# A change to a kernel

A Trainium2 kernel in raw Bass. Each change is traced through the code before it is run; then its result is given, and at the end why.

## The inputs

From the reference program:

~~~python
D_MODEL = 1024
BATCH = 1
SEQ = 256
DEPTH = 2
CHUNK = 64
Q_BLOCK = 128
HEAD_DIM = 64
N_HEADS_TOTAL = D_MODEL // HEAD_DIM
N_HEADS_B = N_HEADS_TOTAL // 4
N_HEADS_A = (N_HEADS_TOTAL - N_HEADS_B) // 2
N_HEADS_C = N_HEADS_TOTAL - N_HEADS_A - N_HEADS_B
DIFF_QK_DIM = HEAD_DIM // 2
DIFF_V_DIM = HEAD_DIM
WIDTH_A = N_HEADS_A * HEAD_DIM
WIDTH_B = N_HEADS_B * DIFF_V_DIM
WIDTH_C = N_HEADS_C * HEAD_DIM
B_QK_WIDTH = N_HEADS_B * 2 * DIFF_QK_DIM
D_MIX = WIDTH_A + WIDTH_B + WIDTH_C
IN_COLS = 3 * WIDTH_A + 2 * B_QK_WIDTH + WIDTH_B + 3 * WIDTH_C
LEFT_CHUNKS = 8
BAND = (LEFT_CHUNKS + 1) * CHUNK
REL_CLIP = 128
D_FF = 2816
NORM_EPS = 1e-6
NEG_INF = -1e30
FFN_RESIDUAL_WEIGHT = 0.5
MEM_LEN = 256
NSA_HEADS = 8
NSA_GROUPS = 2
NSA_HEAD_DIM = 64
CMP_BLOCK = 32
CMP_STRIDE = 16
CMP_HIDDEN = 4 * NSA_HEAD_DIM
SEL_BLOCK = 64
N_SEL = 16
WINDOW = 512
NSA_QBLOCK = 64
FORCE_SCORE = 1e4
GLA_HEADS = 4
GLA_HEAD_DK = 64
GLA_HEAD_DV = 128
GLA_RANK = 16
GLA_TAU = 16.0
def setup_inputs(seed=0):
    out = dict(first_inputs(seed))
    for name, value in second_inputs(seed + 1).items():
        if name != "x":
            out[name + "_2"] = value
    return out
def setup_inputs(seed=0):
    import zlib
    import numpy as np
    out = dict(_drawn_inputs(seed))
    spreads = {}
    factors = {'diff_lambda_q1': 3.687,
     'diff_lambda_k1': 8.0,
     'mem_2': 2.956,
     'ln_mix_2': 8.0,
     'b_merge_2': 8.0,
     'nsa_q_norm_2': 8.0,
     'nsa_k_norm_2': 8.0,
     'cmp_pe_2': 30.772,
     'gla_b_gate_2': 8.0,
     'gla_norm_2': 8.0,
     'mem_norm_2': 8.0,
     'mem_w_kv_2': 2.824,
     'mem_q_norm_2': 8.0,
     'mem_k_norm_2': 8.0,
     'ln_mlp_2': 5.934}
    for name, (base, spread) in spreads.items():
        noise = np.random.default_rng([zlib.crc32(name.encode()), seed]).standard_normal(out[name].shape)
        drawn = base * np.exp(spread * noise) if base else spread * noise
        out[name] = jnp.asarray(drawn.astype(out[name].dtype))
    for name, factor in factors.items():
        out[name] = (out[name] * factor).astype(out[name].dtype)
    return out
~~~

## The kernel

This version passes the check below. Parts that the changes do not touch are left out, as marked.

~~~python
import math
from collections import Counter
from contextlib import ExitStack
from dataclasses import dataclass
from typing import Any
import numpy as np
import concourse.bass as bass
from concourse import mybir
F32 = mybir.dt.float32
F32R = mybir.dt.float32r
BF16 = mybir.dt.bfloat16
I32 = mybir.dt.int32
# ... lines 13 to 16 left out
S = 256
MT = S // P
D = 1024
KD = D // P
L = 2
# ... lines 22 to 24 left out
PIECE = 1024
HEAD = P + 3 * L * KD
RING = 7
RING_HI = 5
FIRST_HALVES = 3
AHEAD = 4
D_FF = 2816
FFN_STRIPS = D_FF // 256
# ... lines 33 to 37 left out
FFN_PIECES = FFN_STRIPS * 6
PIECES1 = 2 * FFN_PIECES + COLS1 // 512 * 4 + KD
MLP_STRIPS = 4096 // 512
N_CMP = 15
PIECES2 = 2 * 4 + 13 * 4 + 12 + KD + MLP_STRIPS * 8
PIECES = L * (PIECES1 + PIECES2)
LEVELS = (128, 64, 32, 16, 8, 4, 2, 1)
SCORE, TURNED, OUT = (4, 5), 6, 7
# ... lines 46 to 48 left out
VALUE_COL = {"stick": [768, 896, 2048], "band": [2176, 2304, 2432]}
# ... lines 50 to 69 left out
def mix1_order():
# ... lines 71 to 74 left out
    for piece in pieces:
# ... lines 76 to 80 left out
        for step in MIX1_STEPS.get(piece, "").split():
            what, at = step.split(":")
            if what in ("take", "norm", "row"):
                order.append((what, int(at)))
            elif what == "qk":
                order.append((what, KINDS[at]))
            else:
                order.append((what, KINDS[at[0]], int(at[1])))
# ... lines 89 to 149 left out
class Memory:
# ... lines 151 to 154 left out
    lo: Any
    x: Any
    h_hi: Any
    h_lo: Any
# ... lines 159 to 176 left out
SEMAPHORES = (
    "hi", "lo", "half_hi", "half_lo", "used", "rows", "quarter",
# ... lines 179 to 199 left out
def memory(nc, T, stack):
    def sb(name, shape, dtype=F32):
        return stack.enter_context(nc.sbuf_tensor(name, list(shape), dtype))
    with nc.sbuf_tensor("raw", [P, RING, PIECE], F32) as raw:
        pass
    lo = sb("lo", [P, RING, PIECE], F32R)
    return Memory(
        nc=nc, T=T, raw=raw, lo=lo,
        h_hi=sb("h_hi", [P, KD, S], F32R),
        h_lo=sb("h_lo", [P, KD, S], F32R),
        hi=sb("hi", [P, RING_HI, PIECE], F32R),
# ... lines 211 to 224 left out
class Views:
    def __init__(self, M):
        big, special, extra, consts, small = M.big, M.special, M.extra, M.consts, M.small
        at = [0]
        def cell(n):
            at[0] += n
            assert at[0] <= 500, at
            return small[:, at[0] - n:at[0]]
        self.ident = consts[:, 0:P]
        self.pre1 = consts[:, P:HEAD].rearrange("p (l i k) -> p l i k", l=L, i=3)
# ... lines 235 to 259 left out
        self.pre2 = special[:, 5600:5648].rearrange("p (l i k) -> p l i k", l=L, i=3)
# ... lines 261 to 281 left out
        self.soft2 = [big[:, at:at + 1024].rearrange("p (b c) -> p b c", b=2) for at in (1024, 4096)]
# ... lines 283 to 309 left out
        self.w1 = [[a[:, at:at + 1024] for a, at in places] for places in (
# ... lines 311 to 317 left out
        self.decays = [big[:, at:at + 1024].rearrange("p (l t) -> p l t", l=4) for at in (4688, 5712)]
# ... lines 319 to 367 left out
def sp_program(M, V, sem, landed):
    sp, T = M.nc.sync, M.T
    n = Counter()
    def piece():
# ... lines 372 to 376 left out
        used = slice(0, 2 * half_width(c))
# ... lines 378 to 393 left out
        load(V.band, T["band"][layer])
        if layer == 0:
            load(V.mem_rows, T["mem"].rearrange("b (m p) d -> p (b m) d", p=P), "mem_rows")
    def second_mixer(layer):
        if layer == 0:
            sp.wait_ge(sem["xlo"], 8 * 3 * L)
            load(V.masks_flat, T["masks"], "masks")
        else:
            sp.wait_ge(sem["x"], 4 * (3 * L + 2 * layer - 1))
        for target, name in ((V.w2, "w2"), (V.w_gate, "w_gate"), (V.pe_rows, "pe"), (V.b_gate, "b_gate")):
            load(target, T[name][layer])
        load(V.gla_gain, T["gla_gain"][layer].rearrange("(p o) -> p o", o=1))
        load(V.mem_gain, T["mem_gain"][layer])
        for target, name in ((V.b_merge, "b_merge"), (V.gain12, "gain12")):
            load(target, T[name][layer].partition_broadcast(P))
        load(V.cmp_gain, T["cmp_gain"][layer].partition_broadcast(32))
        load(V.mem_turned, T["mem_turned"], "mem_in")
    def first_stage():
        n["piece"] += 1
        for i in range(2):
            sp.dma_start(V.first[i], T["first"][i]).then_inc(sem[f"first{i}"], 16)
        piece()
        sp.dma_start(V.x_turned, T["x_turned"]).then_inc(sem["x_turned"], 16)
        for _ in range(2):
            piece()
        for m in range(MT):
            if m:
                sp.wait_ge(sem["used"], 1)
                sp.wait_ge(sem["xlo"], 4)
            piece()
            sp.dma_start(M.x[:, m, :], T["x"].rearrange("b (m p) d -> p (b m) d", p=P)[:, m, :]).then_inc(
                sem[f"x_in{m}"], 16)
        load(M.consts[:, HEAD:], T["consts"][:, HEAD:], "const")
        load(V.pre2, T["pre2"].rearrange("l p i k -> p l i k"), "pre2")
        sp.wait_ge(sem["cells"], 1)
        for m in range(MT):
            load(V.pos_i[:, m:m + 1], T["positions"].rearrange("b (p o) -> p (b o)", o=1)[m * P:m * P + P, :], "rot")
        ends = T["positions"].rearrange("b (n t) -> (b n) t", t=16)
        for g in range(2):
            sp.dma_start(V.pos_i[16 * g:16 * g + 15, 2:3], ends[1:16, 15:16],
                         allow_slow_non_contiguous=True).then_inc(sem["rot"], 16)
        load(V.inv_freq, T["consts"][:, HEAD + 848:HEAD + 856], "rot")
    for layer in range(L):
        if layer == 0:
            first_stage()
        else:
            for _ in range(8):
                piece()
        first_mixer(layer)
        while n["piece"] < layer * PIECES1 + PIECES1 - FFN_PIECES + 8:
            piece()
        if layer == L - 1:
            second_mixer(0)
        while n["piece"] < (layer + 1) * PIECES1:
            piece()
    for layer in range(L):
        while n["piece"] < L * PIECES1 + layer * PIECES2 + 8:
            piece()
        for kv in range(2):
            if kv:
                sp.wait_ge(sem["z_nk"], layer + 1)
            for i, target in enumerate(V.w1[kv]):
                piece()
                sp.dma_start(target, T["w1"][layer, kv, i]).then_inc(sem[f"w1_{kv}"], 16)
        while n["piece"] < L * PIECES1 + (layer + 1) * PIECES2 - 8 * MLP_STRIPS + 8:
            piece()
        if layer + 1 < L:
            second_mixer(layer + 1)
        while n["piece"] < L * PIECES1 + (layer + 1) * PIECES2:
            piece()
def halves_before(s):
    gated = L * 2 * FFN_STRIPS
    return s if s < gated else gated + 2 * (s - gated)
def half_width(c):
    at = (c - L * PIECES1) % PIECES2 if c >= L * PIECES1 else 0
    z3 = 4 * STRIPS2.index("z3")
    return WIDTH_Z3 if z3 <= at < z3 + 4 else PIECE // 2
def in_mixer(c):
    block, at = divmod(c, PIECES1) if c < L * PIECES1 else divmod(c - L * PIECES1, PIECES2)
    if c < L * PIECES1:
# ... lines 474 to 483 stand in the diff
    pool = M.nc.gpsimd
    for c in range(FIRST_HALVES):
        for i in range(2):
            w = slice(512 * i, 512 * i + 512)
            raw = M.raw[:, c, w] if c else V.first_weights[i]
            pool.wait_ge(sem["hi" if i else "half_hi"], c + 1)
            pool.tensor_tensor(M.lo[:, c, w], raw, f32(M.hi[:, c, w]), ALU.subtract).then_inc(
                sem["lo"] if i else sem["half_lo"], 1)
    quarters = 0
    for c in range(FIRST_HALVES, PIECES):
        slot, slot_hi = c % RING, c % RING_HI
        pool.wait_ge(sem["hi"], c + 1)
        if by_halves(c):
            for i in range(2):
                w = slice(512 * i, 512 * i + 512)
                pool.tensor_tensor(M.lo[:, slot, w], M.raw[:, slot, w], f32(M.hi[:, slot_hi, w]),
                                   ALU.subtract).then_inc(sem["lo"] if i else sem["half_lo"], 1)
            continue
        parts = 4 if in_mixer(c) else 1
        if parts == 4:
            pool.wait_ge(sem["lo"], c)
        for i in range(parts):
            whole = 2 * half_width(c)
            w = slice(i * whole // parts, (i + 1) * whole // parts)
            t = pool.tensor_tensor(M.lo[:, slot, w], M.raw[:, slot, w], f32(M.hi[:, slot_hi, w]), ALU.subtract)
            if i == parts - 1:
                t.then_inc(sem["lo"], 1)
            elif c < L * PIECES1:
                t.then_inc(sem["quarter"], 1)
                quarters += 1
                pool.wait_ge(sem["quarter"], quarters)
def pe_program(M, V, sem):
    pe, psum, hi, lo = M.nc.tensor, M.psum, M.hi, M.lo
    h_hi, h_lo, y_hi, y_lo, soft, qT, kT = M.h_hi, M.h_lo, M.y_hi, M.y_lo, M.soft, M.qT, M.kT
    n = Counter()
    free = {0: None, 1: None, "turned": None, "out": None, "idle": None}
    def nxt(name, k=1):
        n[name] += k
        return n[name]
    def wait_free(bank):
        if free[bank]:
            pe.wait_ge(sem[free[bank][0]], free[bank][1])
    def product(out, lhs_hi, lhs_lo, rhs_hi, rhs_lo, start, stop):
# ... lines 527 to 539 stand in the diff
                t = product(psum[:, bank + m, 0:cols], a_hi[:, k, m * P:m * P + P], a_lo[:, k, m * P:m * P + P],
                            hi[:, slot_hi, w], lo[:, slot, w], k == 0, k == KD - 1)
        t.then_inc(sem["used"], 1)
    def turned_strip_piece(c, j, bank):
        pe.wait_ge(sem["lo"], c + 1)
        slot, slot_hi = c % RING, c % RING_HI
        for i in range(2):
            k = 2 * j + i
            for block in range(4):
                w = slice(512 * i + P * block, 512 * i + P * block + P)
                out = psum[:, bank + block // 2, block % 2 * S:block % 2 * S + S]
                pe.matmul(out, hi[:, slot_hi, w], h_hi[:, k, :], start=k == 0 and block % 2 == 0, stop=False,
                          skip_group_check=True)
                pe.matmul(out, hi[:, slot_hi, w], h_lo[:, k, :], start=False, stop=False, skip_group_check=True)
                t = pe.matmul(out, lo[:, slot, w], h_hi[:, k, :], start=False, stop=k == KD - 1, skip_group_check=True)
        t.then_inc(sem["used"], 1)
    def rows_tile(c, m, kt, a_hi, a_lo, banks, start, stop, between=lambda: None):
        slot, slot_hi = c % RING, c % RING_HI
        for i in range(2):
            if i:
                between()
            w = slice(i * 512, i * 512 + 512)
            t = product(psum[:, banks[m] + i, :], a_hi[:, kt, m * P:m * P + P], a_lo[:, kt, m * P:m * P + P],
# ... lines 563 to 584 stand in the diff
        t = rows_tile(c, m, kt, a_hi, a_lo, banks, False, stop, lambda: None if m else wait_right(c))
        if m:
            t.then_inc(sem["used"], 1)
        elif stop:
            t.then_inc(sem["f"], 1)
    def last_rows(c, kts, a_hi, a_lo, banks, turn, ylo={}):
        for m in range(MT):
            for i, kt in enumerate(kts):
                if m and i == len(kts) - 1 and turn:
                    turn()
                if m == 0 and i in ylo:
                    pe.wait_ge(sem["ylo"], ylo[i])
                half_rows(c + i, m, kt, a_hi, a_lo, banks, i == len(kts) - 1)
    def turned_tile(src, m, pairs, banks, ready, until):
        f = n["feats"]
        for pair in pairs:
            if ready and pair % 2 == 0:
                pe.wait_ge(sem[ready], until + 2 * m + pair // 2 + 1)
            if m:
                pe.wait_ge(sem["xlo"], 8 * f + pair + 1)
            for i in range(2):
                k = 2 * pair + i
                t = pe.transpose(psum[:, banks[pair], i * P:i * P + P], src[:, m, k * P:k * P + P], V.ident)
            t.then_inc(sem["xt"], 1)
    def enter(src, banks, ready, until, c, tile_piece, pair_of):
        f = n["feats"]
        for m in range(MT):
            for j in range(4):
                if m == 0:
                    wait_left(c + j)
                pe.wait_ge(sem["xlo"], 8 * f + 4 * m + pair_of(j) + 1)
                t = tile_piece(c + j, m, j)
                if m:
                    t.then_inc(sem["used"], 1)
                elif j > 1:
                    turned_tile(src, 1, range(2 * j - 4, 2 * j - 2), banks, ready, until)
        n["feats"] += 1
    def strip_tile(c, m, j):
        slot, slot_hi = c % RING, c % RING_HI
        for i in range(2):
            if i and m == 0:
                wait_right(c)
            k, w = 2 * j + i, slice(i * 512, i * 512 + 512)
            t = product(psum[:, m, :], h_hi[:, k, m * P:m * P + P], h_lo[:, k, m * P:m * P + P],
                        hi[:, slot_hi, w], lo[:, slot, w], k == 0, k == KD - 1)
        return t
    def turn_x(banks):
        stage = n["stage"]
        turned_tile(M.x, 0, range(4), banks, "x", 4 * (stage - 1))
    def enter_stage(c, banks):
        stage = n["stage"]
        n["stage"] += 1
        enter(M.x, banks, "x", 4 * (stage - 1), c, strip_tile, lambda j: j)
    def first_stage():
        def multiply_zeros(times):
            for _ in range(times):
                pe.matmul(psum[:, OUT, 0:P], M.big[:, 0:P], M.big[:, 0:P], start=True, stop=True)
        def first_piece():
            for k in range(2):
                w = slice(512 * k, 512 * k + 512)
                pe.wait_ge(sem["hi" if k else "half_hi"], 1)
                pe.wait_ge(sem["xhi"], k + 1)
                for m in range(MT):
                    pe.matmul(psum[:, m, :], h_hi[:, k, m * P:m * P + P], hi[:, 0, w], start=k == 0, stop=False)
                pe.wait_ge(sem["xlo"], k + 1)
                for m in range(MT):
                    pe.matmul(psum[:, m, :], h_lo[:, k, m * P:m * P + P], hi[:, 0, w], start=False, stop=False)
            for k in range(2):
                pe.wait_ge(sem["lo" if k else "half_lo"], 1)
                for m in range(MT):
                    t = pe.matmul(psum[:, m, :], h_hi[:, k, m * P:m * P + P], lo[:, 0, 512 * k:512 * k + 512],
                                  start=False, stop=False)
            t.then_inc(sem["used"], 1)
        def high_first(c, j, bank):
            slot, slot_hi = c % RING, c % RING_HI
            parts = [(2 * j + i, m, slice(512 * i, 512 * i + 512)) for i in range(2) for m in range(MT)]
            pe.wait_ge(sem["hi"], c + 1)
            for k, m, w in parts:
                if c == j and m == 0:
                    pe.wait_ge(sem["xhi"], k + 1)
                pe.matmul(psum[:, bank + m, :], h_hi[:, k, m * P:m * P + P], hi[:, slot_hi, w], start=k == 0, stop=False)
            for k, m, w in parts:
                if c == j and m == 0:
                    pe.wait_ge(sem["xlo"], k + 1)
                pe.matmul(psum[:, bank + m, :], h_lo[:, k, m * P:m * P + P], hi[:, slot_hi, w], start=False, stop=False)
            for k, m, w in parts:
                if c < FIRST_HALVES and k == 2 * j:
                    pe.wait_ge(sem["half_lo"], c + 1)
                else:
                    pe.wait_ge(sem["lo"], c + 1)
                t = pe.matmul(psum[:, bank + m, :], h_hi[:, k, m * P:m * P + P], lo[:, slot, w], start=False,
# ... lines 676 to 685 left out
    def feed_forward(c, strips, gated, n0, turn_next, begun=False):
        kts = 2 if gated else 4
        def project(c, s):
# ... lines 689 to 691 left out
            for j in range(4):
                strip_piece(c + j, j, h_hi, h_lo, 2 if second else 0)
# ... lines 694 to 710 left out
        def columns(m, i, half, stop=False):
            kt, w = order[i], slice(512 * half, 512 * half + 512)
            toks = slice(m * P, m * P + P)
            return product(psum[:, 4 + 2 * m + half, :], y_hi[:, kt, toks], y_lo[:, kt, toks], hi[:, (c + i) % RING_HI, w],
                           lo[:, (c + i) % RING, w], False, stop)
        if gated:
            pe.wait_ge(sem["ylo"], done - 1)
            for i in range(2):
                pe.wait_ge(sem["lo"], c + i + 1)
# ... lines 720 to 723 left out
            pe.wait_ge(sem["lo"], c + 4)
# ... lines 725 to 736 left out
        else:
# ... lines 738 to 741 left out
            for half in range(2):
                w = slice(512 * half, 512 * half + 512)
                for i, kt in enumerate(order):
                    t = product(psum[:, 6 + half, :], y_hi[:, kt, P:S], y_lo[:, kt, P:S], hi[:, (c + i) % RING_HI, w],
                                lo[:, (c + i) % RING, w], False, i == 3)
# ... lines 747 to 765 left out
    def causal_outs(first, v, col, start, at=(0, 1, 2)):
        for i in range(2):
            pe.wait_ge(sem["pt"], nxt("pt"))
        for block, toks in ((0, slice(0, P)), (1, slice(P, S)), (2, slice(P, S))):
            for g in range(2):
                t = pe.matmul(psum[64 * g:64 * g + 64, OUT, col + toks.start:col + toks.stop], v[g][:, block // 2, :],
                              soft[:, (first + g) % 2, 1, at[block] * P:at[block] * P + P], start=start and block < 2,
# ... lines 773 to 788 left out
    def mix1(layer, c0, turn_next):
        turned_qk = {}
        def diff_score(first, strip):
# ... lines 792 to 795 left out
            for m, (at, keys) in enumerate(DIFF_AT):
                for row in range(4):
                    r = slice(32 * row, 32 * row + 32)
                    bank = diff_banks(strip)[row // 2][row % 2]
                    t = pe.matmul(psum[:, bank, at:at + keys], qT[r, first // 2, m * P:m * P + P],
# ... lines 801 to 804 left out
        def diff_turn(h):
            pe.wait_ge(sem["prob"], nxt("prob", MT))
            wait_free("turned")
            for m, (at, keys) in enumerate(DIFF_AT):
                for col in range(0, keys, P):
                    t = pe.transpose(psum[:, TURNED, at + col:at + col + P], V.diff_soft[h % 2][m][:, 0, col:col + P],
# ... lines 811 to 856 left out
        def head_outs(kind, u):
            wait_free("out")
            at = VALUE_COL[kind][u // 2]
            causal_outs(0, [V.z1[:, :, at + 64 * g:at + 64 * g + 64] for g in range(2)], S * (u // 2 % 2), True,
                        (0, 2, 1) if kind == "stick" else (0, 1, 2))
            free["out"] = ("y1lo", nxt("y1lo"))
        for step in mix1_order():
            what = step[0]
            if what == "strip":
# ... lines 866 to 873 left out
                elif i:
                    strip_piece(c0 + 4 * i + j, j, h_hi, h_lo, 2 * (i % 2))
# ... lines 876 to 937 left out
    def mix2(layer, c0, turn_next):
# ... lines 939 to 974 left out
        def gla_score(hp, u, strip):
# ... lines 976 to 978 left out
            banks = idle_banks(strip) if part else SCORE
# ... lines 980 to 988 left out
            for hh, i in order:
# ... lines 990 to 1005 left out
                t = pe.matmul(psum[:, banks[hh], i * P:i * P + P], lhsT, rhs, start=True, stop=True,
# ... lines 1007 to 1129 left out
        for step in mix2_order():
            what = step[0]
            if what == "strip":
# ... lines 1133 to 1139 left out
                a_hi, a_lo = (y_hi, y_lo) if name in ("mk", "mv") else (h_hi, h_lo)
                if name == "mk" and j == 0:
                    pe.wait_ge(sem["par"], 16 * (9 * L + 9 * (layer + 1)))
                if i:
                    strip_piece(piece[step], j, a_hi, a_lo, 2 * (i % 2), layer if name == "mk" else None)
# ... lines 1145 to 1159 left out
                free["out"] = ("z_cmp", layer + 1)
            elif what == "windows":
                kv = step[1]
                pe.wait_ge(sem["doubled"], layer + 1)
                pe.wait_ge(sem["mlo"], 4 * layer + 2)
                wait_free(kv)
                for g in range(2):
                    for m in range(MT):
                        col = ((m * 2 + kv) * 2 + g) * 128
                        t = pe.transpose(psum[:, SCORE[kv], g * S + m * P:g * S + m * P + P],
                                         V.doubled[:, col:col + 128], V.ident)
                t.then_inc(sem["wt"], 1)
                free[kv] = ("wsum", nxt("wsum"))
            elif what == "mem" and step[1] == 8:
                pe.wait_ge(sem["z_mq"], layer + 1)
                pe.wait_ge(sem["gains"], layer + 1)
                turn_qk("mem_q")
                ready_qk["mem"] = n["qk"]
            elif what == "mem" and step[1] == 4:
                pe.wait_ge(sem["mkey"], layer + 1)
                turn_qk("mem_k")
            elif what == "mem_unit":
                t = step[1]
                if t < 4:
                    mem_score(t)
                if 0 <= t - 1 < 4:
                    turn_blocks((t - 1) % 2, [0, S, P, S + P])
                if 0 <= t - 2 < 4:
                    mem_out(t - 2)
            elif what == "gla":
                gla_step(step[1])
            elif what == "decay" and step[2] == 3:
                n["eb"] += 2
            elif what == "gla_unit":
                hp, m = step[1:]
                if m:
                    gla_out(hp, m - 1)
                if m < MT:
                    for u in (2 * m, 2 * m + 1):
                        gla_score(hp, u, strip_now)
            elif what == "nsa":
                nsa_step(step[1])
            elif what == "nsa_unit":
                t = step[1]
                if t in (0, 1, 3):
                    nsa_score(t)
                if t % 2 == 0 and t >= 4:
                    nsa_outs(t - 3)
                    if t + 1 < NSA_UNITS:
                        nsa_score(t + 1)
                if 0 <= t - 1 < NSA_UNITS:
                    nsa_turn(t - 1)
            elif what == "rows":
                b, i = step[1:]
                second, right = lambda: None, lambda m: None
                if b == 2 and i == 0:
                    wait_free("idle")
                    free["idle"] = None
                    evicted(len(names))
                    second = lambda: evicted(len(names) + 1)
                if b == 0 and i == 0:
                    pe.wait_ge(sem["branch"], 6 * layer + 1)
                    second = lambda: pe.wait_ge(sem["branch"], 6 * layer + 3)
                    right = lambda m: pe.wait_ge(sem["branch"], 6 * layer + 2 * m + 2)
                if b == 1 and i == 0:
                    for bank in (0, 1, "turned", "out"):
                        wait_free(bank)
                kt = Y2_TILE[b] + i
                pe.wait_ge(sem["y2lo"], 10 * layer + Y2_EVENT[kt])
                rows(piece[step], kt, y_hi, y_lo, ROWS2[b], i == 0, i == 3, second, right)
            elif what == "last_branch":
                kt = Y2_TILE[1] + 2
                pe.wait_ge(sem["y2lo"], 10 * layer + Y2_EVENT[kt + 1])
                for i in range(2):
                    half_rows(last_c + i, 0, kt + i, y_hi, y_lo, ROWS2[1], i == 1)
                half_rows(last_c, 1, kt, y_hi, y_lo, ROWS2[1], False)
                pe.wait_ge(sem["branch"], 6 * layer + 6)
                rows_tile(last_c + 1, 1, kt + 1, y_hi, y_lo, ROWS2[1], False, True,
                          lambda: turned_tile(V.merged, 0, range(2), (0, 1, 2, 3), "merged", 4 * layer)
                          ).then_inc(sem["used"], 1)
                c = last_c + 2
                turned_tile(V.merged, 0, range(2, 4), (0, 1, 2, 3), "merged", 4 * layer)
                enter(V.merged, (0, 1, 2, 3), "merged", 4 * layer, c,
                      lambda cc, m, j: rows_tile(cc, m, j, h_hi, h_lo, (4, 6), j == 0, False), lambda j: j // 2)
                pe.wait_ge(sem["xlo"], 8 * n["feats"])
                last_rows(c + 4, range(4, KD), h_hi, h_lo, (4, 6), turn_next)
                c += KD
        return c
    low, high = (2, 3, 4, 5), (4, 5, 6, 7)
    turn_low, turn_high = lambda: turn_x(low), lambda: turn_x(high)
    c = 0
    first_stage()
    for layer in range(L):
        if layer:
            enter_stage(c, low)
        c = feed_forward(c, FFN_STRIPS, True, 2 * layer * FFN_STRIPS, turn_low, layer == 0)
        pe.wait_ge(sem["const"], 16)
        enter_stage(c, low)
        c = mix1(layer, c, turn_high)
        enter_stage(c, high)
        c = feed_forward(c, FFN_STRIPS, True, (2 * layer + 1) * FFN_STRIPS, turn_low)
    for layer in range(L):
        enter_stage(c, low)
        c = mix2(layer, c, turn_low)
        enter_stage(c, low)
        c = feed_forward(c, MLP_STRIPS, False, 4 * FFN_STRIPS + layer * MLP_STRIPS, turn_low if layer < L - 1 else None)
    assert c == PIECES
def act_program(M, V, sem, landed):
    act, psum, T = M.nc.scalar, M.psum, M.T
    y_hi, soft = M.y_hi, M.soft
    n = Counter()
    pturn = {0: None, 1: None}
    def nxt(name, k=1):
        n[name] += k
        return n[name]
    def own(instruction):
        instruction.then_inc(sem["act"], 1)
        act.wait_ge(sem["act"], nxt("act"))
    def load(target, source, name="par", **how):
        act.dma_start(target, source, **how).then_inc(sem[name], 16)
    def exp_and_ln():
        act.preload_act_table_set("natural_log_exp_and_others")
    def round_piece(c):
        if c >= PIECES or c < n["rounded"]:
            return
        n["rounded"] = c + 1
        slot, slot_hi = c % RING, c % RING_HI
        act.wait_ge(landed[slot], 16 * (c // RING + (slot > 0)))
        if c >= RING_HI:
            act.wait_ge(sem["used"], c - RING_HI + 1)
        used = slice(0, 2 * half_width(c))
        act.activation(M.hi[:, slot_hi, used], M.raw[:, slot, used], ACT.Copy).then_inc(sem["hi"], 1)
    def rsqrt(cells, spare=None):
        v, t, y = cells
        act.wait_ge(sem["var"], nxt("var"))
        own(act.activation(t, spare[2] if spare else v, ACT.Ln))
        if spare:
            act.activation(y, t, ACT.Exp, scale=-0.5)
            y = spare[0]
        act.activation(y, t, ACT.Exp, scale=-0.5).then_inc(sem["guess"], 1)
        return nxt("rstd")
    def feature_tile(gain, out_hi, banks, m):
        toks = slice(m * P, m * P + P)
        for pair, bank in enumerate(banks):
            act.wait_ge(sem["xt"], 8 * (n["feats"] - 1) + 4 * m + pair + 1)
            for i in range(2):
                k = 2 * pair + i
                t = act.activation(out_hi[:, k, toks], psum[:, bank, i * P:i * P + P], ACT.Copy,
                                   scale=1.0 if gain is None else gain[:, k:k + 1])
            t.then_inc(sem["xhi"], 1)
        n["feats"] += m
    def features(gain, out_hi, banks, between=None, squares=None):
        for m in range(MT):
            feature_tile(gain, out_hi, banks, m)
            if m == 0 and between:
                between()
        for m in range(MT if squares else 0):
            squares(m)
    def x_features(gain, banks, between=None):
        stage = n["stage"]
        n["stage"] += 1
        def squares(m):
            act.wait_ge(sem["x"], 4 * stage - 2 + 2 * m)
            t = act.activation(V.work_sq[:, m, :], M.x[:, m, :], ACT.Square, accum_out=V.x_cells[0][:, m:m + 1])
            if m:
                t.then_inc(sem["ss"], 1)
        features(gain, M.h_hi, banks, between, squares)
# ... lines 1327 to 1337 left out
    def halves_squares(bank):
        left, right = V.f_left, V.f_right
# ... lines 1340 to 1344 left out
        act.activation(V.work_sq[:, 0, 512:D], psum[:, bank + 1, :], ACT.Square, accum_out=right).then_inc(sem["fss"], 1)
        act.wait_ge(sem["fss"], nxt("fss"))
        t, y = (a[:, 0:1] for a in V.f_cells[2:4])
        own(act.activation(t, right, ACT.Ln, scale=1.0 / D, bias=left))
        act.activation(y, t, ACT.Exp, scale=-0.5).then_inc(sem["fguess"], 1)
    def last_rows(c, n_kt, bank, norm, by_halves=False):
        round_piece(c + AHEAD)
        f = nxt("f")
        if by_halves:
# ... lines 1354 to 1439 left out
    def mix1(layer, c0, rstd):
# ... lines 1441 to 1449 left out
        def diff_exponentials(strip):
            done = nxt("mn", 4 * MT) - 4 * MT
            for head, banks in enumerate(diff_banks(strip)):
                for j in range(2):
                    for m, (at, keys) in enumerate(DIFF_AT):
# ... lines 1455 to 1457 left out
                        t = act.activation(psum[:, banks[1], at:at + keys] if j else prob, prob, ACT.Exp, scale=-1.0,
# ... lines 1459 to 1517 left out
    def mix2(layer, c0, rstd):
# ... lines 1519 to 1565 left out
        for step in mix2_order():
# ... lines 1567 to 1667 left out
            elif what == "last_branch":
                rest = last_rows(last_c, 2, 0, False)
                c = last_c + 2
                features(None, M.h_hi, (0, 1, 2, 3), rest)
# ... lines 1672 to 1697 left out
    def first_stage(gain):
# ... lines 1699 to 1701 left out
        def high(pair):
            for i in range(2):
                k = 2 * pair + i
                act.activation(M.h_hi[:, k, :], V.x_pairs[pair][:, i * S:i * S + S], ACT.Copy,
# ... lines 1706 to 1750 left out
    for layer in range(L):
# ... lines 1752 to 1761 left out
    for layer in range(L):
# ... lines 1763 to 1765 left out
        c, rest = feed_forward(c, MLP_STRIPS, False, 4 * FFN_STRIPS + layer * MLP_STRIPS, rstd)
    assert c == PIECES
    rows_out = T["out"].rearrange("b (m p) d -> p (b m) d", p=P)
    for m, w, done in ((0, slice(0, D), 2), (1, slice(0, 512), 3), (1, slice(512, D), 4)):
        act.wait_ge(sem["x"], 4 * (L * 5 - 1) + done)
        act.dma_start(rows_out[:, m, w], M.x[:, m, w]).then_inc(sem["stored"], 16)
    act.wait_ge(sem["stored"], 48)
def dve_program(M, V, sem):
# ... lines 1774 to 1809 left out
    def feature_tile(gain, out_hi, out_lo, banks, m):
        toks = slice(m * P, m * P + P)
        for pair, bank in enumerate(banks):
# ... lines 1813 to 1823 left out
    def features(gain, out_hi, out_lo, banks, between=None):
        for m in range(MT):
            feature_tile(gain, out_hi, out_lo, banks, m)
            if m == 0 and between:
                between()
    def x_features(gain, banks, between=None):
        features(gain, M.h_hi, M.h_lo, banks, between)
        dve.wait_ge(sem["ss"], nxt("ss"))
        return root(V.x_cells, D)
    def first_features(gain, banks):
        for pair, bank in enumerate(banks):
            dve.wait_ge(sem[("first0", "first1", "x_turned", "x_turned")[pair]], 16)
            own(dve.tensor_copy(psum[:, bank, :], V.x_pairs[pair]))
            for i in range(2):
                k = 2 * pair + i
                dve.wait_ge(sem["xhi"], nxt("xhi"))
                dve.scalar_tensor_tensor(M.h_lo[:, k, :], psum[:, bank, i * S:i * S + S], gain[:, k:k + 1],
                                         f32(M.h_hi[:, k, :]), ALU.mult, ALU.subtract).then_inc(sem["xlo"], 1)
# ... lines 1842 to 1865 left out
    def add_norm(gain, bank, by_halves=False):
        if by_halves:
# ... lines 1868 to 1972 left out
    def mix1(layer, c0, rstd):
# ... lines 1974 to 1976 left out
        def score(kind, u):
            if kind == "stick":
                n["score"] += 2
            elif kind == "diff":
                dve.wait_ge(sem["score"], nxt("score"))
                for head, banks in enumerate(diff_banks(strip_now)):
                    for m, (at, keys) in enumerate(DIFF_AT):
                        table = V.alibi[:, u + head, (1 - m) * P:(1 - m) * P + keys]
                        wait_used(prob_used, 2 * head + m)
                        for j, bank in enumerate(banks):
                            dve.tensor_tensor_reduce(V.diff_soft[head][m][:, 0, S * j:S * j + keys], psum[:, bank, at:at + keys],
# ... lines 1988 to 1992 left out
        def finish(kind, u):
# ... lines 1994 to 1996 left out
            elif kind == "diff":
                dve.wait_ge(sem["exp"], nxt("exp"))
                head, bank = u % 2, diff_banks(strip_now)[u % 2][1]
                for m, (at, keys) in enumerate(DIFF_AT):
# ... lines 2001 to 2008 left out
                    dve.scalar_tensor_tensor(prob, psum[:, bank, at:at + keys], ratio, prob, ALU.mult,
# ... lines 2010 to 2018 left out
        def turn(kind, u):
            slot = u % 2
            if kind == "diff":
                dve.wait_ge(sem["pturn"], nxt("pturn", MT))
                for m, (at, keys) in enumerate(DIFF_AT):
# ... lines 2024 to 2026 left out
                    dve.tensor_copy(V.diff_soft[u % 2][m][:, 1, 0:keys],
                                    psum[:, TURNED, at:at + keys]).then_inc(sem["pt"], 1)
# ... lines 2029 to 2101 left out
    def mix2(layer, c0, rstd):
# ... lines 2103 to 2338 left out
        def nsa_unit(t):
# ... lines 2340 to 2360 left out
            elif t < NSA_UNITS:
                j, b, g = (t - 1) // 4, (t - 1) // 2 % 2, (t - 1) % 2
                at = (1 + b) * 8 + 2 * j + g
                normalise(t % 2, SEG, [V.gates[:, m, at:at + 1] for m in range(MT)])
# ... lines 2365 to 2385 left out
        for step in mix2_order():
# ... lines 2387 to 2464 left out
            elif what == "last_branch":
# ... lines 2466 to 2471 left out
                features(None, M.h_hi, M.h_lo, (0, 1, 2, 3), second_tile)
# ... lines 2473 to 2518 left out
    def query_gain(layer, s):
        if s == 6:
            dve.wait_ge(sem["par"], 16 * (9 * L + 9 * (layer + 1)))
# ... lines 2522 to 2532 left out
    for layer in range(L):
# ... lines 2534 to 2542 left out
        c, rest = feed_forward(c, FFN_STRIPS, True, (2 * layer + 1) * FFN_STRIPS, rstd, V.post[2],
                               (lambda s: query_gain(0, s - 2)) if layer == L - 1 else None)
    dve.wait_ge(sem["pre2"], 16)
    for layer in range(L):
# ... lines 2547 to 2549 left out
        c, rest = feed_forward(c, MLP_STRIPS, False, 4 * FFN_STRIPS + layer * MLP_STRIPS, rstd, None,
                               (lambda s: query_gain(1, s)) if layer + 1 < L else None, layer == L - 1)
# ... lines 2552 to 2557 left out
        sem = {name: stack.enter_context(nc.semaphore("s_" + name)) for name in SEMAPHORES}
# ... lines 2559 to 2564 left out
def pieces_of(w, cols):
    K, N = w.shape
    per = PIECE // cols
    a = w.reshape(K // P // per, per, P, N // cols, cols)
    return a.transpose(3, 0, 2, 1, 4).reshape(-1, P, PIECE)
def narrow_pieces(w):
    pairs = w.reshape(KD // 2, 2, P, WIDTH_Z3).transpose(0, 2, 1, 3).reshape(-1, P, 2 * WIDTH_Z3)
    return np.pad(pairs, ((0, 0), (0, 0), (0, PIECE - 2 * WIDTH_Z3)))
def ffn_pieces(up, down, strips, rows_per):
    u = up.reshape(strips, 4, P, PIECE)
    d = down.reshape(strips, rows_per, P, PIECE)
# ... lines 2576 to 2582 left out
def stream_of(a):
    parts = []
    for l in range(L):
# ... lines 2586 to 2594 left out
    for l in range(L):
# ... lines 2596 to 2612 left out
        parts += [laid["rows", 1][2:], pieces_of(a["w_out_2"][l], 1024),
                  ffn_pieces(pieces_of(a["w_up_2"][l], 512), pieces_of(a["w_down_2"][l], 1024), MLP_STRIPS, 4)]
# ... lines 2615 to 2617 left out
def shape_constants():
# ... lines 2619 to 2644 left out
    lam = [0.8 - 0.6 * math.exp(-0.3 * l) for l in range(L)]
# ... lines 2646 to 2649 left out
def kernel(**inputs):
# ... lines 2651 to 2657 left out
    at = np.arange(S)[None, :] - np.arange(P)[:, None] + 127
    stream = stream_of(a)
    x_turned = a["x"][0].T.reshape(KD // 2, 2, P, S).transpose(0, 2, 1, 3).reshape(KD // 2, P, 2 * S)
    arrays = {
# ... lines 2662 to 2671 left out
        "band": np.ascontiguousarray(band[:, :, at].transpose(0, 2, 1, 3)),
        "pre2": np.stack([by_tile(a[n]) for n in ("ln_mix_2", "ln_mlp_2", "mem_norm_2")], 2),
        "w1": np.stack([np.stack([pieces_of(w, 256) for w in a["cmp_w1_2"][l]]) for l in range(L)]),
        "w2": np.ascontiguousarray(a["cmp_w2_2"].reshape(L, 2, 2, P, 64).transpose(0, 3, 1, 2, 4)),
        "w_gate": a["gla_w_gate_2"],
        "pe": np.ascontiguousarray(a["cmp_pe_2"].reshape(L, 2, 16, P).transpose(0, 3, 1, 2)),
        "b_gate": by_tile(a["gla_b_gate_2"]),
        "b_merge": a["b_merge_2"].reshape(L, -1),
# ... lines 2680 to 2693 left out
~~~

## The check

Each version is built for the chip and then run in the instruction-level simulator with its race detector on. The run must end, and the outputs must be finite and agree with the reference within bounds. A version can fail by a data race, a semaphore race, a deadlock, NaN or inf, wrong values, a read of memory that it has not written, or a refusal by the build. The simulator fills memory that was never written with NaN and refuses most reads of bytes that still belong to an earlier tile.

## Change 1, to the kernel above

~~~diff
--- before.py
+++ after.py
@@ -474,10 +474,7 @@
         return FFN_PIECES + 6 <= at < PIECES1 - FFN_PIECES - 4
     return 12 <= at < PIECES2 - 8 * MLP_STRIPS - KD - 4
 def by_halves(c):
-    if c < L * PIECES1:
-        return c % PIECES1 in (FFN_PIECES + 3, PIECES1 - FFN_PIECES + 3) or c > PIECES1 and c % PIECES1 == 3
-    at = (c - L * PIECES1) % PIECES2
-    return at in (3, PIECES2 - 8 * MLP_STRIPS - 1, PIECES2 - 8 * MLP_STRIPS + 3)
+    return c >= FIRST_HALVES and not in_mixer(c) and half_width(c) == PIECE // 2
 def halves_until(c):
     return FIRST_HALVES + sum(by_halves(i) for i in range(FIRST_HALVES, c + 1))
 def pool_program(M, V, sem):
@@ -527,13 +524,23 @@
         pe.matmul(out, lhs_hi, rhs_hi, start=start, stop=False)
         pe.matmul(out, lhs_hi, rhs_lo, start=False, stop=False)
         return pe.matmul(out, lhs_lo, rhs_hi, start=False, stop=stop)
+    def wait_left(c):
+        if by_halves(c):
+            pe.wait_ge(sem["half_lo"], halves_until(c))
+        else:
+            pe.wait_ge(sem["lo"], c + 1)
+    def wait_right(c):
+        if by_halves(c):
+            pe.wait_ge(sem["lo"], c + 1)
     def strip_piece(c, j, a_hi, a_lo, bank, memory=None):
-        pe.wait_ge(sem["lo"], c + 1)
+        wait_left(c)
         slot, slot_hi = c % RING, c % RING_HI
         cols = half_width(c)
         if memory is not None:
             pe.wait_ge(sem["mlo"], 4 * memory + j + 1)
         for i in range(2):
+            if i:
+                wait_right(c)
             k = 2 * j + i
             for m in range(MT):
                 w = slice(i * cols, i * cols + cols)
@@ -563,22 +570,18 @@
                         hi[:, slot_hi, w], lo[:, slot, w], start, stop)
         return t
     def rows(c, kt, a_hi, a_lo, banks, start, stop=False, second=lambda: None, right=lambda m: None):
-        pe.wait_ge(sem["lo"], c + 1)
+        def right_half(m):
+            if m == 0:
+                wait_right(c)
+            right(m)
+        wait_left(c)
         for m in range(MT):
             if m:
                 second()
-            t = rows_tile(c, m, kt, a_hi, a_lo, banks, start, stop, lambda: right(m))
+            t = rows_tile(c, m, kt, a_hi, a_lo, banks, start, stop, lambda: right_half(m))
             if stop and m == 0:
                 t.then_inc(sem["rows"], 1)
         t.then_inc(sem["used"], 1)
-    def wait_left(c):
-        if by_halves(c):
-            pe.wait_ge(sem["half_lo"], halves_until(c))
-        else:
-            pe.wait_ge(sem["lo"], c + 1)
-    def wait_right(c):
-        if by_halves(c):
-            pe.wait_ge(sem["lo"], c + 1)
     def half_rows(c, m, kt, a_hi, a_lo, banks, stop):
         if m == 0:
             wait_left(c)
~~~

### Trace

1. The diff, hunk by hunk.
 - `by_halves(c)`: was a short list of pieces. Becomes `c >= FIRST_HALVES and not in_mixer(c) and half_width(c) == PIECE // 2`. Touches the Pool loop over `M.lo`, the counts on `half_lo`, and `halves_until`.
 - `wait_left` and `wait_right` are moved above `strip_piece`, bodies unchanged.
 - `strip_piece`: its `lo` wait of c + 1 becomes `wait_left(c)`, with `wait_right(c)` before i = 1.
 - `rows`: its `lo` wait becomes `wait_left(c)`. `right_half(m)` calls `wait_right(c)` at m = 0 and then the caller's `right(m)`.
 - The old definitions of the two waits are removed. No buffer, bank or shape changes.

2. Sizes. FFN_STRIPS = 11 and FFN_PIECES = 66. MLP_STRIPS = 8. PIECES2 = 8 + 52 + 12 + 8 + 64 = 144. In a block of the second kind, `in_mixer` ends with `12 <= at < PIECES2 - 8 * MLP_STRIPS - KD - 4`, which is 12 <= at < 68. The old list there was at in (3, 79, 83). The new set is at 0..11 and 68..143, less any z3 piece. The z3 strip lies among the projection strips, before at = 60, so it does not affect 68..143.

3. Pool side. For c >= 3 with `by_halves(c)` true, Pool does columns 0:512 and increments `half_lo`, then columns 512:1024 and increments `lo`. Each piece still raises `lo` once, so the value c + 1 stays the full-piece count. `half_lo` gets 3 from the first loop and then one per split piece. `halves_until(c)` is 3 plus the split pieces up to and including c. For c = 3: at 3 is outside the mixer and `half_width` gives 512, so the value is 4. Pool's fourth increment of `half_lo` is that of piece 3. The counts match by the same function on both sides.

4. Could Pool overwrite a `lo` slot too early, now that it works in halves? Pool first waits for `hi` >= c + 1, and ACT's rounding waits for `used` >= c - 4. The last user of that `lo` slot was c - 7, covered by that value. Both halves come after the one wait. Closed.

5. `strip_piece`. At i = 0 it reads columns 0:cols. With `by_halves` true, cols = 512, which is exactly the half that `half_lo` covers. At i = 1 `wait_right` demands `lo` >= c + 1. With `by_halves` false, `wait_left` demands the full `lo`. For z3 pieces cols differs from 512, but the third term of `by_halves` keeps those whole. Closed by `half_width(c) == PIECE // 2`.

6. `rows`. At m = 0, `rows_tile` calls `between()` before i = 1, and that reaches `wait_right(c)`. At m = 1 the whole piece has been waited for. The caller's `right(m)` still runs for both m. Closed.

7. Name order: `wait_left` stands before its users, in the same enclosing function. All captured names exist. Closed.

8. Now the readers that the diff leaves alone, since the set of split pieces grew under them.
 - `turned_strip_piece`: waits for `lo` >= c + 1. Safe.
 - `first_piece`, `high_first`: below FIRST_HALVES they use `half_lo` at c + 1 and `lo`, unchanged. For piece 3 the other branch waits for `lo` >= 4. Safe.
 - Gated `feed_forward`: prints `pe.wait_ge(sem["lo"], c + i + 1)` and `c + 4`. Both are full waits. The wait lines of the ungated branch are left out.
 - `half_rows`: `wait_left(c)` at m = 0, and `wait_right(c)` through its lambda. At m = 1 the piece is complete. Safe.
 - `enter` with `strip_tile`: `wait_left(c + j)`, then `if i and m == 0: wait_right(c)`. Safe for all four j.

9. `enter` has one more printed caller, in `last_branch` of `mix2`:
 `lambda cc, m, j: rows_tile(cc, m, j, h_hi, h_lo, (4, 6), j == 0, False)`.
 Here `between` keeps its default `lambda: None`. Which pieces are these? `c = last_c + 2` starts the `w_out_2` pieces. The stream puts `laid["rows", 1][2:]`, `w_out` (8 pieces), then the MLP's 64. So `w_out_2` is at 72..79, and `enter` takes 72, 73, 74, 75.
 Under the old list none of these was split (only 79 was, and it goes through `last_rows` and `half_rows`). `wait_left` was then a wait on the full `lo`. Under the new rule all four are outside 12..67 and have width 512, so all are split.

10. Run j = 0, m = 0, cc at 72. PE: `wait_left(72)` waits only for `half_lo` >= `halves_until`. Then comes the `xlo` wait. Then `rows_tile` i = 0 reads `lo[:, slot, 0:512]`, which is covered. `between()` does nothing. i = 1 reads `lo[:, slot, 512:1024]` into bank 5. The writer is Pool's second `tensor_tensor` of that piece, which signals only `lo`. PE has waited for no `lo` value that includes it: the preceding `half_rows` waits reach pieces 70 and 71.

11. Does another chain order it? The wait for `half_lo` of piece 73 comes at j = 1, after the read. The waits for `xlo` follow DVE work on features that depends on `xt` and ACT's `xhi`, not on this piece's `lo`. ACT's path to Pool would be reuse of the `hi` slot: piece 77 takes the slot of 72, and ACT's rounding of 77 waits for `used` through 72, so it lies after this read. PE's own later `used` increments cannot order it either. Some DVE and ACT lines of `last_branch` are left out, but the printed signals supply no edge from Pool's right half to PE.

12. The middle trip j = 1 (73) and the last, j = 3 (75), have the same gap: `half_lo` covers the left columns only. At m = 1 j = 0, piece 72 is ordered by the later `half_lo` waits, since Pool's increments follow its earlier ones; for 75 even the second tile has no visible `lo` wait before `last_rows`. The Trainium skill's architecture page states that the engines run in parallel and that unsynchronised concurrent access to one memory is a real hazard. Issue on Pool does not hold PE back.

13. Kind of failure. Stale bytes of piece c - 7 would be finite and could give wrong values. But the accesses are unordered whatever the timing, so a race detector likely meets them first. No wait lacks its increments, so nothing hangs. The semaphores rise monotonically from one engine, so no semaphore race is seen.

14. Weighing. `strip_piece` and `rows` were converted correctly. The row-shaped `enter` in `last_branch` was not, and the widened `by_halves` now reaches it. The forecast is a data race on `M.lo` columns 512:1024, between Pool's subtract and PE's matmuls, at pieces 72..75 of the first second-kind block. The remaining doubt is an edge in the omitted lines.

Verdict before the run: it fails with a data race (chance of passing: 5 in 100).

### Result

The version failed with a data race.

~~~text
RaceCondition: Single-core race (core 0)
READ(lo) without proper synchronization with prior op WRITE(lo) which is Pool instruction #1003, but this READ is only synchronized with Pool instructions through #1002.
Prior Instruction I-2982 :  PL TensorTensor out=[dt.float32r@lo_set+1536:[[7168, 128], [1, 512]]] in=[dt.float32@raw_set+1536:[[7168, 128], [1, 512]], dt.float32@hi_set+512:[[5120, 128], [1, 512]]] op=AluOpType.subtract  update:S[s_lo]++1
Current Instruction I-11056 :  PE Matmult out=[dt.float32@psum_set+2560:[[4096, 128], [1, 512]]] in=[dt.float32r@lo_set+1536:[[7168, 128], [1, 512]], dt.float32r@h_hi_set:[[2048, 128], [1, 128]]] start_tensor_calc=False stop_tensor_calc=False tile_size=(128, 128) tile_position=(0, 0) 
~~~

## Trying a fix

Steps 9 and 10 found it: `lo_set+1536` is slot 1, columns 512:1024; `hi_set+512` is slot 0; `psum_set+2560` is bank 5, hence m = 0. Pool #1003 is the right half, #1002 likely the left. The row-shaped `enter` must call `wait_right(cc)`.

~~~diff
--- before.py
+++ after.py
@@ -1244,5 +1244,6 @@
                 turned_tile(V.merged, 0, range(2, 4), (0, 1, 2, 3), "merged", 4 * layer)
                 enter(V.merged, (0, 1, 2, 3), "merged", 4 * layer, c,
-                      lambda cc, m, j: rows_tile(cc, m, j, h_hi, h_lo, (4, 6), j == 0, False), lambda j: j // 2)
+                      lambda cc, m, j: rows_tile(cc, m, j, h_hi, h_lo, (4, 6), j == 0, False,
+                                                 lambda: None if m else wait_right(cc)), lambda j: j // 2)
                 pe.wait_ge(sem["xlo"], 8 * n["feats"])
                 last_rows(c + 4, range(4, KD), h_hi, h_lo, (4, 6), turn_next)
~~~

At m = 0 each of the pieces 72 to 75 now waits for `lo` >= cc + 1 before its right columns, and the m = 1 reads follow in PE order. Pool raises that count right after the left half without needing PE, so no deadlock is added, and no count changes. The printed `rows_tile` callers are then all covered. The doubt is the ungated `feed_forward`, whose wait lines are left out and whose down pieces are now split. Chance of passing: 83 in 100.

The patched version passed the check.

The run confirms that the four pieces of `enter` in `last_branch` are ordered, and that no second fault stood behind them in the simulator; the patched version was not run on a chip. The patch cures the fault and keeps the wide `by_halves`; it gives up only the unsafe start on the right half. The cause's "must call `wait_right(cc)`" is too strong: a full `lo` wait before `rows_tile` would also order the read.

## Why change 1 failed

The deciding rule is in the code: Pool's right half increments `lo`, not `half_lo`, so the `half_lo` count of a piece permits a read of that piece's left columns and not of its right ones. Before the change `by_halves` was false for these four pieces, and `wait_left` met the full `lo` value, so the default `between` was harmless.

A chip can be harmed: the Trainium skill's architecture page says engines run in parallel and unsynchronised access to the same memory is a real hazard. PE may then read old bytes (not run).

The trace in hindsight. Steps 9 and 10 decided it and hold. The result settles the doubt in steps 11 and 14 about an ordering edge in omitted lines: there is none for this pair. Step 8 left the wait lines of the ungated `feed_forward` open; the patched version keeps the wider `by_halves` and passed, so the simulator found no race there. The z3 position in step 2 rests on the unprinted STRIPS2. Step 13's "Stale bytes of piece c - 7" does not fit the code: `memory` leaves the `with` of `raw` before it allocates `lo` in the same shape, so `lo` most likely takes the same bytes, and an early read would meet the loaded weights of piece c before the subtraction. The verdict does not rest on that sentence.

To carry over. When a change lets more pieces be published in two halves under two semaphores, list every reader of those pieces, callers that rely on a default callback included, and check that each one's first read of the second half is ordered after that half's write, by a wait on the second semaphore or by another wait that implies it, such as one for a later count from the same engine.
